# A change to a kernel

A Trainium2 kernel in Tile. Each change is traced through the code before it is run; then its result is given, and at the end why.

## The inputs

From the reference program:

~~~python
D_MODEL = 2048
BATCH = 1
SEQ = 256
DEPTH = 1
D_MIX = D_MODEL
MLSTM_WIDTH = D_MIX // 2
MLSTM_HEADS = 4
MLSTM_HEAD_DIM = MLSTM_WIDTH // MLSTM_HEADS
MLSTM_CHUNK = 128
CONV_WIDTH = 4
S5_WIDTH = D_MIX - MLSTM_WIDTH
S5_GROUP = 16
S5_GROUPS = S5_WIDTH // S5_GROUP
S5_STATE = 64
S5_DT_MIN = 1e-3
S5_DT_MAX = 1e-1
PEER_HEADS = 8
PEER_NKEYS = 128
PEER_EXPERTS = PEER_NKEYS * PEER_NKEYS
PEER_TOPK = 16
PEER_QDIM = 256
PEER_BLOCK = 128
RMS_EPS = 1e-6
N_IN = 4 * MLSTM_WIDTH + 2 * MLSTM_HEADS + S5_WIDTH
HEAD_DIM = 128
SB_HEADS = 6
SB_BLOCK = 128
DIL_GROUPS = ((128, 1), (512, 4), (2048, 16))
DIL_HEADS_PER_GROUP = 2
DIL_HEADS = DIL_HEADS_PER_GROUP * len(DIL_GROUPS)
GLA_HEADS = 4
GLA_DK = 128
GLA_DV = 256
GLA_GATE_RANK = 16
GLA_GATE_TAU = 16.0
GLA_CHUNK = 64
N_BRANCH = 3
D_FF = -(-8 * D_MODEL // (3 * 256)) * 256
N_MOD = 6
EPS = 1e-6
SB_W = SB_HEADS * HEAD_DIM
DIL_W = DIL_HEADS * HEAD_DIM
DIL_OUT_W = DIL_HEADS_PER_GROUP * HEAD_DIM
def setup_inputs(seed=0):
    out = dict(first_inputs(seed))
    for name, value in second_inputs(seed + 1).items():
        if name != "x":
            out[name + "_2"] = value
    return out
def setup_inputs(seed=0):
    import zlib
    import numpy as np
    out = dict(_drawn_inputs(seed))
    spreads = {}
    factors = {'s5_lambda_re': 47.088,
     'norm1_gain_2': 8.0,
     'norm2_gain_2': 8.0,
     'sb_q_gain_2': 34.215,
     'sb_k_gain_2': 30.419,
     'dil_q_gain_2': 8.0,
     'dil_k_gain_2': 8.0,
     'b_gla_a_2': 8.0,
     'gla_out_gain_2': 8.0}
    for name, (base, spread) in spreads.items():
        noise = np.random.default_rng([zlib.crc32(name.encode()), seed]).standard_normal(out[name].shape)
        drawn = base * np.exp(spread * noise) if base else spread * noise
        out[name] = __import__('jax').numpy.asarray(drawn.astype(out[name].dtype))
    for name, factor in factors.items():
        out[name] = (out[name] * factor).astype(out[name].dtype)
    return out
~~~

## The kernel

This version passes the check below. Parts that the changes do not touch are left out, as marked.

~~~python
import math
from contextlib import ExitStack, contextmanager
import numpy as np
import concourse.bass as bass
import concourse.bacc as bacc
import concourse.tile as tile
from concourse import mybir
from concourse.bass_utils import run_bass_kernel_spmd
F32 = mybir.dt.float32
F32R = mybir.dt.float32r
BF16 = mybir.dt.bfloat16
I32 = mybir.dt.int32
# ... lines 13 to 15 left out
OP = mybir.AluOpType
# ... lines 17 to 19 left out
D = 2048
T = 256
# ... lines 22 to 30 left out
ADA = 80, 160
# ... lines 32 to 64 left out
        return z.reshape(128, -1)
    dt = np.broadcast_to(a["s5_log_dt"][0][:, None], (64, 64))
    o["s5p"] = np.concatenate([gp(a["s5_lambda_re"][0]), gp(a["s5_lambda_im"][0]), gp(dt),
                               gp(a["s5_b_re"][0]), gp(a["s5_b_im"][0]),
                               gp(a["s5_c_re"][0].transpose(0, 2, 1)), gp(a["s5_c_im"][0].transpose(0, 2, 1))], axis=1)
    o["s5d"] = rows(a["s5_d"][0].reshape(2, 4, 8, 16).transpose(1, 0, 2, 3))
    glu = a["s5_glu_w"][0].reshape(8, 8, 16, 2, 16)
    bd = np.zeros((8, 16, 8, 2, 8, 16), glu.dtype)
    for g8 in range(8):
        bd[g8, :, :, :, g8, :] = glu[:, g8].transpose(1, 0, 2, 3)
    o["glu"] = bd.reshape(128, 8 * 2 * 128)
    o["w_out"] = pack(a["w_out"][0], [512] * 4)
    o["wq"] = pack(a["peer_wq"][0], [512] * 4)
    o["subk"] = a["peer_subkeys"][0].transpose(2, 0, 1).reshape(128, 256)
    o["peer_u"] = pack(a["peer_u"][0].T, [512] * 32)
    o["peer_v"] = a["peer_v"][0]
    o["fg_row"] = rows(a["final_g"])
    o["c"] = a["c_2"]
    o["w_ada"] = a["w_ada_2"][0].T
    w = a["w_in_2"][0]
    cut = np.cumsum([768] * 6 + [512, 512, 1024, 1024, 16])
    sq, sk, sv, dq, dk, dv, gq, gk, gv, gr, ga, gates = np.split(w, cut, axis=1)
    o["w_in_2"] = pack(np.concatenate([ga, gq, gk, gv, sq, sk, sv, dq, dk, dv, gr], axis=1), W2_TILES)
    gates = gates.reshape(D, 3, 4, 512)
    o["w_gates"] = pack(np.concatenate([gates[:, b, n] for n in range(4) for b in range(3)], axis=1), [512] * 12)
    o["w_br"] = np.concatenate([pack(a[f"w_br_{b}_2"][0], [512] * 4) for b in ("sb", "dil", "gla")])
    o["w_out_2"] = pack(a["w_out_2"][0], [512] * 4)
    wf = a["w_ffn_in_2"][0].reshape(D, 2, 22, 256).transpose(0, 2, 1, 3).reshape(D, -1)
    o["w_ffn_in"] = pack(wf, [512] * 22)
    o["w_ffn_out"] = pack(a["w_ffn_out_2"][0], [512] * 4)
    hg = [cols(a[f"{n}_2"][0]) for n in ("sb_q_gain", "sb_k_gain", "dil_q_gain", "dil_k_gain", "gla_out_gain")]
    o["vecs2"] = np.concatenate([cols(a["norm1_gain_2"][0]), cols(a["norm2_gain_2"][0]), cols(a["b_ada_2"][0])] + hg,
                                axis=1)
    o["w_gla_a"] = a["w_gla_a_2"][0]
    o["b_gla_a"] = rows(a["b_gla_a_2"][0])
    return {k: np.ascontiguousarray(v) for k, v in o.items()}
def later(f):
    yield from f()
class Kern:
    def __init__(self, tc, A, ctx):
        self.tc, self.nc, self.A, self.ctx = tc, tc.nc, A, ctx
        self.side = [[], [], []]
        self.GB, self.heads = {}, set()
    def pool(self, name, bufs=1, space=None):
        return self.ctx.enter_context(self.tc.tile_pool(name=name, bufs=bufs, space=space) if space is not None
                                      else self.tc.tile_pool(name=name, bufs=bufs))
    def dump(self, name, ap):
        if name in self.A:
            self.nc.sync.dma_start(self.A[name], ap)
    def add_side(self, gen, q=0):
        self.side[q].append(gen)
    def step(self, n=1):
        for q in self.side:
            for _ in range(n):
                while q:
                    try:
                        next(q[0])
# ... lines 122 to 129 stand in the diff
        self.c = c = self.pool("const")
        self.act = self.pool("act")
        self.psG = self.pool("psg", 4, PSUM)
        self.psS = self.pool("pss", 4, PSUM)
        self.dram = self.pool("dram", 1, DRAM)
        jp = c.tile([128, 128], I32, name="jp")
        nc.gpsimd.iota(jp, pattern=[[1, 128]], base=0, channel_multiplier=-1)
        self.ident = c.tile([128, 128], F32, name="ident")
        nc.vector.tensor_scalar(self.ident, jp, 0.0, None, op0=OP.is_equal)
        self.tri = c.tile([128, 128], F32, name="tri")
        nc.vector.tensor_scalar(self.tri, jp, 0.0, None, op0=OP.is_ge)
        self.ones = c.tile([128, 128], F32, name="ones")
        nc.vector.memset(self.ones, 1.0)
        self.jp = jp
        self.iota = c.tile([128, 128], F32, name="iota")
        nc.gpsimd.iota(self.iota, pattern=[[1, 128]], base=0, channel_multiplier=0,
                       allow_small_or_imprecise_dtypes=True)
        self.macc = c.tile([128, 192], F32, name="macc")
        self.vecs = c.tile([128, 8 * 16], F32, name="vecs")
    def bank(self):
        return self.psS.tile([128, 512], F32, name="b")
    @contextmanager
    def stream(self, raws, sc, splits):
        old = getattr(self, "st", None), getattr(self, "stp", None)
        with self.tc.tile_pool(name="stream", bufs=1) as st:
            self.st, self.stp = st, (raws, sc, splits)
            yield
        self.st, self.stp = old
    def raw(self, src, n):
        r = self.st.tile([128, RC], F32, name="raw", bufs=self.stp[0])
        self.nc.sync.dma_start(r[:, :n], src)
        return r
    def split(self, r, n):
        nc = self.nc
        _, sc, bufs = self.stp
        h = self.st.tile([128, sc], F32R, name="wh", bufs=bufs)
        l = self.st.tile([128, sc], F32R, name="wl", bufs=bufs)
        nc.scalar.activation(h[:, :n], r, AF.Copy)
        nc.vector.tensor_tensor(l[:, :n], r, h[:, :n].bitcast(F32), op=OP.subtract)
        return h, l
    def gemm(self, wname, widths, KT, xh, xl, cb, steps=1, base=0, ks=None):
        nc, w = self.nc, self.A[wname]
        off = base
        ka, kb = ks or (0, KT)
        sc = self.stp[1]
        for i, wn in enumerate(widths):
            P = [self.psG.tile([128, 512], F32, name="g") for _ in range(2)]
            per = RC // wn
            sub = max(1, sc // wn)
            for k0 in range(ka, kb, per):
                kn = min(per, kb - k0)
                r = self.raw(bass.AP(tensor=w.tensor, offset=w.offset + off + 128 * k0 * wn,
                                     ap=[[kn * wn, 128], [1, kn * wn]]), kn * wn)
                for j0 in range(0, kn, sub):
                    jn = min(sub, kn - j0)
                    h, l = self.split(r[:, j0 * wn:(j0 + jn) * wn], jn * wn)
                    for j in range(jn):
# ... lines 187 to 202 left out
    def rsqrt(self, pool, v, name, bufs):
        V = self.nc.vector
# ... lines 205 to 208 left out
        for _ in range(3):
# ... lines 210 to 221 left out
    def load(self, p, src):
        ss = p.tile([128, 2, 4], F32, name="lss")
        X = []
# ... lines 225 to 237 left out
    def norm_T(self, X, r, xh, xl, work, gain, shift=None):
        nc, V = self.nc, self.nc.vector
        for q in range(4):
# ... lines 241 to 245 left out
            for k2 in range(2):
# ... lines 247 to 250 left out
                for i in range(2):
# ... lines 252 to 254 left out
                    if shift is None:
                        nc.scalar.activation(xh[:, k], pi, AF.Copy, scale=g)
                        V.scalar_tensor_tensor(xl[:, k], pi, g, xh[:, k].bitcast(F32), op0=OP.mult, op1=OP.subtract)
                    else:
                        nc.scalar.activation(v[:, i], pi, AF.Identity, scale=g, bias=shift[:, k:k + 1])
# ... lines 260 to 262 left out
    def s5_params(self, p):
# ... lines 264 to 269 left out
        def sm():
            n[0] += 1
            return p.tile([128, 32], F32, name=f"s5s{n[0]}")
        V = nc.vector
        dt, mag, th = sm(), sm(), sm()
        nc.scalar.activation(dt, ldt, AF.Exp)
        V.tensor_tensor(mag, lre, dt, op=OP.mult)
        V.tensor_tensor(th, lim, dt, op=OP.mult)
        nc.scalar.activation(mag, mag, AF.Exp)
        MAGIC = 12582912.0
        k = sm()
        V.tensor_scalar(k, th, 1.0 / (2 * math.pi), MAGIC, op0=OP.mult, op1=OP.add)
        V.tensor_scalar(k, k, MAGIC, None, op0=OP.subtract)
# ... lines 283 to 289 left out
        ab = sm()
# ... lines 291 to 295 left out
        sn, cs = sm(), sm()
        nc.scalar.activation(sn, th, AF.Sin)
        nc.scalar.activation(cs, ab, AF.Sin, scale=-1.0, bias=hp)
        V.tensor_tensor(ar, mag, cs, op=OP.mult)
        V.tensor_tensor(ai, mag, sn, op=OP.mult)
        den, t1, t2, fr, fi, am = sm(), sm(), sm(), sm(), sm(), sm()
        V.tensor_tensor(den, lre, lre, op=OP.mult)
        V.tensor_tensor(t1, lim, lim, op=OP.mult)
        V.tensor_tensor(den, den, t1, op=OP.add)
        V.reciprocal(den, den)
        V.tensor_scalar(am, ar, 1.0, None, op0=OP.subtract)
        yield
        V.tensor_tensor(t1, am, lre, op=OP.mult)
        V.tensor_tensor(t2, ai, lim, op=OP.mult)
        V.tensor_tensor(t1, t1, t2, op=OP.add)
        V.tensor_tensor(fr, t1, den, op=OP.mult)
        V.tensor_tensor(t1, ai, lre, op=OP.mult)
        V.tensor_tensor(t2, am, lim, op=OP.mult)
        V.tensor_tensor(t1, t1, t2, op=OP.subtract)
        V.tensor_tensor(fi, t1, den, op=OP.mult)
# ... lines 316 to 351 left out
        nc, V, q5 = self.nc, self.nc.vector, self.s5
# ... lines 353 to 408 left out
        nc, V = self.nc, self.nc.vector
# ... lines 410 to 432 left out
    def s5_states(self, p):
        E, Vt = self.nc.gpsimd, self.Vt
        S = self.S = p.tile([128, 32, 2, 32], F32, name="s5b")
        a8r, a8i = self.a8
        E.memset(S[:, 0], 0.0)
        for c in range(31):
            t1 = p.tile([128, 2, 32], F32, name="s5t1", bufs=2)
            t2 = p.tile([128, 2, 32], F32, name="s5t2", bufs=2)
            E.tensor_tensor(t1, a8r, S[:, c], op=OP.mult)
            E.tensor_tensor(t2, a8i, S[:, c, ::-1, :], op=OP.mult)
            E.tensor_tensor(t1, t1, Vt[:, c], op=OP.add)
            E.tensor_tensor(S[:, c + 1], t1, t2, op=OP.add)
            if c % 2:
                yield
        for _ in range(12):
            yield
    def s5_out(self, p, q, yg):
        nc, V, q5 = self.nc, self.nc.vector, self.s5
# ... lines 451 to 490 left out
    def s5_glu(self, p, yg, ys):
        nc, V = self.nc, self.nc.vector
# ... lines 493 to 500 left out
        for _ in range(20):
# ... lines 502 to 527 left out
    def mlstm_gates(self, p, gt):
        nc, V = self.nc, self.nc.vector
# ... lines 530 to 533 left out
        nc.scalar.activation(e, e, AF.Exp, scale=-1.0)
        nc.scalar.activation(e, e, AF.Ln, bias=1.0)
        V.tensor_scalar(lf, x, 0.0, None, op0=OP.min)
        V.tensor_tensor(lf, lf, e, op=OP.subtract)
# ... lines 538 to 555 left out
        V.tensor_scalar(mu, mu, 0.0, None, op0=OP.max)
# ... lines 557 to 560 left out
        nc.scalar.activation(w0, w0, AF.Exp)
        self.m0, self.w0 = m0, w0
        cm = p.tile([128, 128], F32, name="mg_cm")
        V.tensor_scalar(cm, self.jp, 0.0, NEG, op0=OP.is_gt, op1=OP.mult)
        self.cm = cm
        yield
    def mlstm_head(self, p, h, qT, kT, V1, hm):
        nc, V = self.nc, self.nc.vector
        for _ in range(2):
            yield
        hh = h % 2
        qh = [qT[:, 2 * hh + i] for i in range(2)]
        kh = [kT[:, 2 * hh + i] for i in range(2)]
# ... lines 574 to 577 left out
        for i in range(2):
            b = self.bank()
            nc.tensor.matmul(b[:, :257], kw[:, i * 128:(i + 1) * 128], V1[:, 0, hh], start=True, stop=True)
            nc.scalar.activation(C0[:, i], b[:, :257], AF.Copy)
        yield
        for c in range(2):
# ... lines 584 to 586 left out
            sm = p.tile([128, 8], F32, name="ml_sm", bufs=2)
            M, em, si, den, rc, ss = (sm[:, i:i + 1] for i in range(6))
            V.tensor_reduce(M, rm, axis=AX.X, op=OP.max)
            a = self.mg_a[:, 0, c * 4 + h:c * 4 + h + 1]
            if c:
                V.tensor_tensor(M, M, self.m0[:, h:h + 1], op=OP.max)
                V.tensor_tensor(si, self.m0[:, h:h + 1], M, op=OP.subtract)
                nc.scalar.activation(si, si, AF.Exp)
# ... lines 595 to 598 left out
            nc.scalar.activation(em, em, AF.Exp, scale=-1.0)
            V.tensor_scalar(M, M, -1.0, None, op0=OP.mult)
            nc.scalar.activation(rm, rm, AF.Exp, bias=M)
# ... lines 602 to 610 left out
            nc.tensor.matmul(b[:, :257], wt, V1[:, c, hh], start=True, stop=True)
            num = p.tile([128, 257], F32, name="ml_num", bufs=2)
            if c:
# ... lines 614 to 616 left out
                nc.scalar.activation(num, b2[:, :257], AF.Copy, scale=si)
# ... lines 618 to 632 left out
    def phase_a(self):
        nc, V, A = self.nc, self.nc.vector, self.A
        with ExitStack() as ex:
            xh = self.act.tile([128, KD, T], F32R, name="xh")
            xl = self.act.tile([128, KD, T], F32R, name="xl")
            with self.tc.tile_pool(name="pa0", bufs=1) as p0:
                nc.gpsimd.dma_start(self.vecs, A["vecs"])
                X, _, r = self.load(p0, A["x"])
# ... lines 641 to 648 left out
            self.add_side(self.s5_params(s5))
            self.add_side(later(lambda: self.s5_taps(s5, 0)))
# ... lines 651 to 663 left out
            self.add_side(self.s5_all(s5, uT, ys))
            self.add_side(self.mlstm_gates(mp, gt), 1)
# ... lines 666 to 669 left out
            def cb(i, P):
                half, kind = divmod(i, 4)
                if kind == 3:
# ... lines 673 to 675 left out
                    return self.add_side(fin(half, og), 1)
# ... lines 677 to 689 left out
                for n in range(4):
# ... lines 691 to 693 left out
                    nc.scalar.activation(y, zp[:, n, 0:T], AF.Copy, scale=cw(0))
# ... lines 695 to 698 left out
                if kind:
                    for h in range(2):
                        self.add_side(self.mlstm_head(mp, half * 2 + h, cur[1], cur[2], cur[0], hm), 1 + h)
            def fin(half, og):
                while not {2 * half, 2 * half + 1} <= self.heads:
# ... lines 704 to 709 left out
            while self.side[0]:
                self.step()
            X = [self.xx.tile([128, D], F32, name=f"X{tb}") for tb in range(2)]
# ... lines 713 to 720 left out
            def mix_hm():
                for q in range(2):
                    for tb in range(2):
# ... lines 724 to 726 left out
                        for n in range(4):
# ... lines 728 to 730 left out
                            nc.scalar.activation(mix_h[:, k, t], bn, AF.Copy, scale=g)
# ... lines 732 to 734 left out
            self.add_side(mix_hm(), 1)
# ... lines 736 to 739 left out
    def mixer_out(self, X, mix_h, mix_l):
        nc, V, A = self.nc, self.nc.vector, self.A
# ... lines 742 to 753 left out
        self.drain()
# ... lines 755 to 757 left out
    def ada(self, cr, j0, j1, every=1):
        nc = self.nc
        nc.gpsimd.dma_start(cr, bass.AP(tensor=self.A["c"].tensor, offset=self.A["c"].offset, ap=[[0, 128], [1, D]]))
        for _ in range(4):
            yield
        nc.scalar.activation(cr, cr, AF.Silu)
        for _ in range(6):
            yield
        w = self.A["w_ada"]
        for j in range(j0, j1):
# ... lines 768 to 771 left out
            for _ in range(every):
                yield
    def peer_scores(self, p, w, xh, xl):
        nc, V, A = self.nc, self.nc.vector, self.A
# ... lines 776 to 790 left out
        def cb(i, P):
            for tb in range(2):
# ... lines 793 to 803 left out
                self.add_side(tops(i, tb, sc))
        self.gemm("wq", [512] * 4, KD, xh, xl, cb)
    def peer_choose(self, w, off):
        nc, V = self.nc, self.nc.vector
        i1T, i2T, wT = self.i1T, self.i2T, self.wT
        for tb in range(2):
# ... lines 810 to 854 left out
            nc.scalar.activation(tv, tv, AF.Exp)
# ... lines 856 to 864 left out
    def peer_u(self, p, AT, xh, xl):
        nc, V = self.nc, self.nc.vector
# ... lines 867 to 882 left out
        self.drain()
    def peer_gates(self, AT):
        nc, V, E = self.nc, self.nc.vector, self.nc.gpsimd
# ... lines 886 to 888 left out
        for t0 in range(0, T, 4):
            b = self.bank()
            for n in range(2):
# ... lines 892 to 895 left out
                E.tensor_tensor(O2[:, n], O2[:, n], bc(self.wT), op=OP.mult)
# ... lines 897 to 912 left out
    def peer_v(self, p, AT, steps=1):
        nc, V = self.nc, self.nc.vector
# ... lines 915 to 940 left out
        self.drain()
        return P
    def peer(self, xh, xl):
        nc, V, A = self.nc, self.nc.vector, self.A
# ... lines 945 to 947 left out
        with self.tc.tile_pool(name="pu", bufs=1) as pu:
# ... lines 949 to 958 left out
            self.add_side(self.peer_choose(w, off))
            self.add_side(self.peer_gates(AT))
# ... lines 961 to 969 left out
            self.add_side(self.ada(z[:, 0], 0, ADA[0], 3), 1)
            P = self.peer_v(pu, AT, steps=1)
        def final_norm(p, p0):
            X = [p0.tile([128, D], F32, name="adac"), p.tile([128, D], F32, name="X1")]
# ... lines 974 to 1003 left out
        V = self.nc.vector
# ... lines 1005 to 1011 left out
        V = self.nc.vector
        m = self.mod(3 * i + 1)
        V.tensor_scalar(m, m, 1.0, None, op0=OP.add)
# ... lines 1015 to 1024 left out
    def masks(self, p):
        nc, V = self.nc, self.nc.vector
# ... lines 1027 to 1033 left out
        V.tensor_scalar(self.tris, jp, 0.0, None, op0=OP.is_lt)
# ... lines 1035 to 1042 left out
        for g, dil in enumerate((1, 4, 16)):
            m = p.tile([128, 384], F32, name="w0", bufs=2)
            V.tensor_scalar(m, df, 0.0, NEG, op0=OP.is_lt, op1=OP.mult)
            if 128 * dil < T:
                m2 = p.tile([128, 384], F32, name="w1", bufs=2)
                V.tensor_scalar(m2, df, 128.0 * dil, NEG, op0=OP.is_gt, op1=OP.mult)
                V.tensor_tensor(m, m, m2, op=OP.add)
            if dil > 1:
                mi = p.tile([128, 384], I32, name="w2", bufs=2)
                V.tensor_scalar(mi, di, dil - 1, None, op0=OP.bitwise_and)
                m2 = p.tile([128, 384], F32, name="w1", bufs=2)
                V.tensor_copy(m2, mi)
                V.tensor_scalar(m2, m2, 0.0, NEG, op0=OP.is_gt, op1=OP.mult)
                V.tensor_tensor(m, m, m2, op=OP.add)
            yield
            for hh in range(2):
                slope = 2.0 ** (-8.0 * (2 * g + hh + 1) / 6.0)
                b = p.tile([128, 384], F32, name=f"dbias{g}{hh}")
                V.scalar_tensor_tensor(b, df, -float(np.float32(slope)), m, op0=OP.mult, op1=OP.add)
                self.dbias.append(b)
            yield
        ii = p.tile([128, 128], I32, name="w0", bufs=2)
        nc.gpsimd.iota(ii, pattern=[[1, 128]], base=0, channel_multiplier=0)
        jj = p.tile([128, 128], I32, name="w1", bufs=2)
        nc.gpsimd.iota(jj, pattern=[[0, 128]], base=0, channel_multiplier=1)
        V.tensor_tensor(ii, ii, jj, op=OP.bitwise_xor)
        xf = p.tile([128, 128], F32, name="w2", bufs=2)
        V.tensor_copy(xf, ii)
        m2 = p.tile([128, 128], F32, name="w1", bufs=2)
        V.tensor_scalar(m2, jp, 0.0, 1000.0, op0=OP.is_lt, op1=OP.mult)
        V.tensor_tensor(xf, xf, m2, op=OP.add)
        self.glm = []
        glm = self.pb.tile([128, 7, 128], U8, name="t", bufs=3)
        for lv in range(-1, 6):
            m = glm[:, lv + 1]
            V.tensor_scalar(m, xf, float(2 ** (lv + 1)), None, op0=OP.is_lt)
            self.glm.append(m)
        V.tensor_copy(self.tri64, self.tri)
        V.memset(self.tri64[0:64, 64:128], 0.0)
        yield
    def headnorm(self, p, s, n):
        nc, V = self.nc, self.nc.vector
        sq = p.tile([128, 512], F32, name="hsq")
        nc.scalar.activation(sq[:, :n * 128], s, AF.Square)
        ss = p.tile([128, n], F32, name="hss", bufs=2)
        V.tensor_reduce(ss, sq[:, :n * 128].rearrange("p (h d) -> p h d", h=n), axis=AX.X, op=OP.add)
        r = self.rstd(p, ss, 128, "hrs")
        sv = s.rearrange("p (h d) -> p h d", h=n)
        V.tensor_tensor(sv, sv, r[:, :, None].to_broadcast([128, n, 128]), op=OP.mult)
    def sb_head(self, p, h):
        nc, V = self.nc, self.nc.vector
        q, k = self.sbqk[:, h], self.sbqk[:, 6 + h]
        b = self.bank()
        nc.tensor.matmul(b[:, 0:256], k[:, 0:128], q, start=True, stop=False, skip_group_check=True)
        nc.tensor.matmul(b[:, 256:384], k[:, 128:256], q[:, 128:256], start=False, stop=True, skip_group_check=True)
        z = p.tile([128, 384], F32, name="w0", bufs=2)
        e = p.tile([128, 384], F32, name="w1", bufs=2)
        lb = p.tile([128, 384], F32, name="w2", bufs=2)
        nc.scalar.activation(z, b[:, :384], AF.Copy, scale=128.0 ** -0.5)
# ... lines 1102 to 1108 stand in the diff
        b = self.bank()
# ... lines 1110 to 1116 stand in the diff
        v = self.vsb
        b = self.bank()
        vs = lambda tb: v[:, tb, h * 128:(h + 1) * 128]
        nc.tensor.matmul(b[:, 0:256], vs(0), lb[:, 0:256], start=True, stop=False, skip_group_check=True)
        nc.tensor.matmul(b[:, 128:256], vs(1), lb[:, 256:384], start=False, stop=True, skip_group_check=True)
        self.put_ob(h, slice(0, 256), b[:, 0:256])
        yield
    def put_ob(self, k, t, src, scale=None):
        nc, V = self.nc, self.nc.vector
        h, l = self.obh[:, k, t], self.obl[:, k, t]
        if scale is None:
            nc.scalar.activation(h, src, AF.Copy)
            V.tensor_tensor(l, src, h.bitcast(F32), op=OP.subtract)
        else:
            nc.scalar.activation(h, src, AF.Copy, scale=scale)
            V.scalar_tensor_tensor(l, src, scale, h.bitcast(F32), op0=OP.mult, op1=OP.subtract)
    def dil_pair(self, p, hh):
        nc, V = self.nc, self.nc.vector
        E, sm = [], p.tile([128, 3, 2], F32, name="dsm")
        e3 = [p.tile([128, 2, 384], F32, name=f"w{i}", bufs=2) for i in range(3)]
        lse = p.tile([128, 3, 2], F32, name="dlse")
        for g in range(3):
            hd = 2 * g + hh
            q, k = self.dqk[:, hd], self.dqk[:, 6 + hd]
            b = self.bank()
            nc.tensor.matmul(b[:, 0:128], q[:, 0:128], k[:, 0:128], start=True, stop=False, skip_group_check=True)
            nc.tensor.matmul(b[:, 128:384], q[:, 128:256], k, start=False, stop=True, skip_group_check=True)
            e = e3[g][:, 0]
            V.scalar_tensor_tensor(e, b[:, :384], 128.0 ** -0.5, self.dbias[hd], op0=OP.mult, op1=OP.add)
            m = p.tile([128, 2], F32, name="dmx", bufs=2)
            for tb, s in enumerate((slice(0, 128), slice(128, 384))):
                V.tensor_reduce(m[:, tb:tb + 1], e[:, s], axis=AX.X, op=OP.max)
            nm = p.tile([128, 2], F32, name="dnm", bufs=2)
            V.tensor_scalar(nm, m, -1.0, None, op0=OP.mult)
            for tb, s in enumerate((slice(0, 128), slice(128, 384))):
                nc.scalar.activation(e[:, s], e[:, s], AF.Exp, bias=nm[:, tb:tb + 1], accum_out=sm[:, g, tb:tb + 1])
            nc.scalar.activation(lse[:, g], sm[:, g], AF.Ln)
            V.tensor_tensor(lse[:, g], lse[:, g], m, op=OP.add)
            E.append(e)
            yield
        m = p.tile([128, 2], F32, name="dmm")
        V.tensor_tensor(m, lse[:, 0], lse[:, 1], op=OP.max)
        V.tensor_tensor(m, m, lse[:, 2], op=OP.max)
        V.tensor_tensor(lse, lse, m[:, None, :].to_broadcast([128, 3, 2]), op=OP.subtract)
        nc.scalar.activation(lse, lse, AF.Exp)
        V.tensor_tensor(m, lse[:, 0], lse[:, 1], op=OP.add)
        V.tensor_tensor(m, m, lse[:, 2], op=OP.add)
        V.tensor_tensor(sm, sm, m[:, None, :].to_broadcast([128, 3, 2]), op=OP.mult)
        V.reciprocal(sm, sm)
        V.tensor_tensor(sm, sm, lse, op=OP.mult)
        yield
        pts = []
        for g in range(3):
            e = E[g]
            for tb, s in enumerate((slice(0, 128), slice(128, 384))):
                V.tensor_scalar(e[:, s], e[:, s], sm[:, g, tb:tb + 1], None, op0=OP.mult)
            b = self.transpose4([e[:, i * 128:(i + 1) * 128] for i in range(3)])
            pt = e3[g][:, 1]
            nc.scalar.activation(pt, b[:, :384], AF.Copy)
            pts.append(pt)
            yield
        o = self.bank()
        for g in range(3):
            vs = lambda tb: self.vdil[:, tb, (2 * g + hh) * 128:(2 * g + hh + 1) * 128]
            nc.tensor.matmul(o[:, 0:256], vs(0), pts[g][:, 0:256], start=g == 0, stop=False, skip_group_check=True)
            nc.tensor.matmul(o[:, 128:256], vs(1), pts[g][:, 256:384], start=False, stop=g == 2, skip_group_check=True)
        self.put_ob(6 + hh, slice(0, 256), o[:, 0:256])
        yield
    def gla(self, p, aT):
        nc, V, E = self.nc, self.nc.vector, self.nc.gpsimd
        wa = p.tile([16, 512], F32, name="T5")
        nc.gpsimd.dma_start(wa, self.A["w_gla_a"])
        ba = p.tile([128, 512], F32, name="hsq")
        nc.gpsimd.dma_start(ba, self.A["b_gla_a"])
        C = self.gqk[:, 8:12]
        for tb in range(2):
            b = self.bank()
            nc.tensor.matmul(b, aT[:, tb * 128:(tb + 1) * 128], wa, start=True, stop=True)
            x = p.tile([128, 512], F32, name="w0", bufs=2)
            e = p.tile([128, 512], F32, name="w1", bufs=2)
            V.tensor_tensor(x, b, ba, op=OP.add)
            V.scalar_tensor_tensor(e, x, -1.0, x, op0=OP.mult, op1=OP.min)
            nc.scalar.activation(e, e, AF.Exp)
            nc.scalar.activation(e, e, AF.Ln, bias=1.0)
            V.scalar_tensor_tensor(x, x, 0.0, e, op0=OP.min, op1=OP.subtract)
            V.tensor_scalar(x, x, 1.0 / 16, None, op0=OP.mult)
            yield
            b = self.bank()
            for h in range(4):
                nc.tensor.matmul(b[:, h * 128:(h + 1) * 128], x[:, h * 128:(h + 1) * 128], self.tri64,
                                 start=h == 0, stop=h == 3, skip_group_check=True)
            nc.scalar.activation(C[:, :, tb * 128:(tb + 1) * 128], b.rearrange("p (h t) -> p h t", h=4), AF.Copy)
            yield
        q, k = self.gqk[:, 0:4], self.gqk[:, 4:8]
        SC = p.tile([128, 3, 4, 128], F32, name="gSC")
        caus = self.tri[:, None, :].to_broadcast([128, 4, 128])
        def pairs(blocks, qe, ke, mask):
            for bi, (jb, ib) in blocks:
                b = self.bank()
                for h in range(4):
                    nc.tensor.matmul(b[:, h * 128:(h + 1) * 128], ke[:, h, jb * 128:(jb + 1) * 128],
                                     qe[:, h, ib * 128:(ib + 1) * 128], start=h == 0, stop=h == 3,
                                     skip_group_check=True)
                bv = b.rearrange("p (h i) -> p h i", h=4)
                if mask is None:
                    nc.scalar.activation(SC[:, bi], bv, AF.Copy)
                elif mask is caus:
                    V.tensor_tensor(SC[:, bi], bv, caus, op=OP.mult)
                else:
                    V.copy_predicated(SC[:, bi], mask[:, None, :].to_broadcast([128, 4, 128]), bv)
        diag = ((0, (0, 0)), (1, (1, 1)))
        C4 = C.rearrange("p h (n c) -> p h n c", c=64)
        for lv in (7, 6, 5, 4, 3, 2, 1, 0):
            Dt = p.tile([128, 4, T], F32, name="w0", bufs=2)
            qe = p.tile([128, 4, T], F32, name="w1", bufs=2)
            ke = p.tile([128, 4, T], F32, name="w2", bufs=2)
            if lv < 6:
                hb = 2 ** lv
                for h in range(4):
# ... lines 1236 to 1242 stand in the diff
                lefts = (0, 2) if lv == 6 else (0, 1)
                for n in range(4):
                    if n in lefts:
                        V.tensor_tensor(D4[:, :, n], last(n), C4[:, :, n], op=OP.subtract)
                        if lv == 7 and n == 0:
                            V.tensor_tensor(D4[:, :, n], D4[:, :, n], last(1), op=OP.add)
                    elif lv == 7 and n == 3:
# ... lines 1250 to 1256 stand in the diff
            yield
            if lv == 7:
                pairs(((2, (0, 1)),), qe, ke, None)
            else:
                pairs(diag, qe, ke, caus if lv == 6 else self.glm[lv + 1])
            yield
        pairs(diag, q, k, self.glm[0])
        yield
        self.o_gla = []
        for h in range(4):
            for ib in range(2):
                b = self.bank()
                v = lambda jb: self.vgla[:, jb, h * 256:(h + 1) * 256]
                if ib:
                    nc.tensor.matmul(b[:, :256], SC[:, 2, h], v(0), start=True, stop=False)
                nc.tensor.matmul(b[:, :256], SC[:, ib, h], v(ib), start=not ib, stop=True)
                o = self.oG[:, ib, h * 256:(h + 1) * 256]
                sq = p.tile([128, 256], F32, name="w0", bufs=2)
                ss = p.tile([128, 1], F32, name="gss", bufs=2)
                nc.scalar.activation(sq, b[:, :256], AF.Square, accum_out=ss)
                r = self.rstd(p, ss, 256, "grs")
                V.tensor_scalar(o, b[:, :256], r, None, op0=OP.mult)
                yield
    def gla_out(self, half, rg):
        nc, V = self.nc, self.nc.vector
        for tb in range(2):
            z = self.oG[:, tb, half * 512:(half + 1) * 512]
            V.tensor_tensor(z, z, rg[:, tb], op=OP.mult)
            b = self.transpose4([z[:, n * 128:(n + 1) * 128] for n in range(4)])
            for n in range(4):
                self.put_ob(8 + half * 4 + n, slice(tb * 128, tb * 128 + 128), b[:, n * 128:(n + 1) * 128],
                            self.v2[:, 132 + n % 2:133 + n % 2])
            yield
    def phase_c(self, get_x):
        nc, V, A = self.nc, self.nc.vector, self.A
        tp = self.tc.tile_pool
        self.xp = self.pool("xp")
        x2d = self.dram.tile([T, D], F32, name="x2d")
        self.modulation()
        with ExitStack() as ex2:
            with tp(name="pn", bufs=1) as pn:
                X, r1, r2 = get_x(pn, self.xp)
                xh = self.act.tile([128, KD, T], F32R, name="xh")
                xl = self.act.tile([128, KD, T], F32R, name="xl")
                self.norm_T(X, r2, xh, xl, pn, self.gain(0), self.mod(0))
                for tb in range(2):
                    for hf in range(2):
                        s = slice(hf * RC, (hf + 1) * RC)
                        x2 = pn.tile([128, RC], F32, name="x2", bufs=2)
                        nc.scalar.activation(x2, X[tb][:, s], AF.Copy, scale=r1[:, tb:tb + 1])
                        nc.gpsimd.dma_start(x2d[tb * 128:(tb + 1) * 128, s], x2)
            with ExitStack() as ex:
                w = ex.enter_context(tp(name="pat", bufs=1))
                self.obh = w.tile([128, 16, T], F32R, name="obh")
                self.obl = w.tile([128, 16, T], F32R, name="obl")
                self.gqk = w.tile([128, 12, T], F32, name="T1")
                self.vgla = w.tile([128, 2, 1024], F32, name="T2")
                self.oG = w.tile([128, 2, 1024], F32, name="oG")
                aT = self.pb.tile([16, T], F32, name="t", bufs=3)
                self.add_side(self.masks(w))
                def heads(P, n, dst, h0, gains):
                    for tb in range(2):
                        s = self.pb.tile([128, 512], F32, name="e", bufs=2)
                        nc.scalar.activation(s[:, :n * 128], P[tb][:, :n * 128], AF.Copy)
                        self.headnorm(w, s[:, :n * 128], n)
                        b = self.transpose4([s[:, i * 128:(i + 1) * 128] for i in range(n)])
                        for i in range(n):
                            nc.scalar.activation(dst[:, h0 + i, tb * 128:(tb + 1) * 128], b[:, i * 128:(i + 1) * 128],
                                                 AF.Copy, scale=gains(h0 + i))
                sbg = lambda h: self.v2[:, 128 + h // 6:129 + h // 6]
                dlg = lambda h: self.v2[:, 130 + h // 6:131 + h // 6]
                def qk_cols(P, c0, n, h0, scale):
                    for tb in range(2):
                        s = self.pb.tile([128, 512], F32, name="e", bufs=2)
                        nc.scalar.activation(s[:, :n * 128], P[tb][:, c0:c0 + n * 128], AF.Copy, scale=scale)
                        b = self.transpose4([s[:, i * 128:(i + 1) * 128] for i in range(n)])
                        V.tensor_copy(self.gqk[:, h0:h0 + n, tb * 128:(tb + 1) * 128],
                                      b[:, :n * 128].rearrange("p (h t) -> p h t", h=n))
                def cb(i, P):
                    if i == 0:
                        for tb in range(2):
                            s = w.tile([128, 16], F32, name="pga", bufs=2)
                            V.tensor_copy(s, P[tb][:, 0:16])
                            b = self.bank()
                            nc.tensor.transpose(b[0:16, 0:128], s, self.ident)
                            V.tensor_copy(aT[:, tb * 128:(tb + 1) * 128], b[0:16, 0:128])
                        qk_cols(P, 16, 2, 0, 128.0 ** -0.5)
                    elif i == 1:
                        qk_cols(P, 0, 2, 2, 128.0 ** -0.5)
                    elif i == 2:
                        qk_cols(P, 0, 4, 4, 1.0)
                    elif i < 5:
                        for tb in range(2):
                            nc.scalar.activation(self.vgla[:, tb, (i - 3) * 512:(i - 2) * 512], P[tb], AF.Copy)
                        if i == 4:
                            self.add_side(self.gla(w, aT))
                    elif i < 8:
                        if i == 5:
                            self.sbqk = w.tile([128, 12, T], F32, name="T3")
                            self.vsb = w.tile([128, 2, 768], F32, name="vsb")
                        heads(P, 4, self.sbqk, 4 * (i - 5), sbg)
                    elif i < 10:
                        wd = 512 if i == 8 else 256
# ... lines 1360 to 1366 stand in the diff
                            self.vdil = w.tile([128, 2, 768], F32, name="T2")
                        heads(P, 4, self.dqk, 4 * (i - 10), dlg)
                    elif i < 15:
                        wd = 512 if i == 13 else 256
                        for tb in range(2):
                            nc.scalar.activation(self.vdil[:, tb, (i - 13) * 512:(i - 13) * 512 + wd], P[tb][:, :wd],
# ... lines 1373 to 1379 stand in the diff
                        rg = self.rg[:, i - 15]
                        for tb in range(2):
                            nc.scalar.activation(rg[:, tb], P[tb], AF.Silu)
                        self.add_side(self.gla_out(i - 15, rg))
                self.adat = self.xp.tile([128, D], F32, name="adac")
                self.add_side(self.ada(self.adat, ADA[0], ADA[1], 3), 1)
                self.gemm("w_in_2", W2_TILES, KD, xh, xl, cb)
                yh = yl = None
                bases = (0, 768 * D, 1024 * D)
                yb = []
                for n in range(4):
                    gates = w.tile([128, 2, 3, 512], F32, name=("T1", "T3")[n % 2])
                    def cb_g(i, P):
                        for tb in range(2):
# ... lines 1394 to 1400 stand in the diff
                        def cb_b(i, P):
                            for tb in range(2):
                                g = gates[:, tb, br]
                                y = yb[n // 2][:, n % 2 * 2 + tb]
                                if br == 0:
                                    V.tensor_tensor(y, g, P[tb], op=OP.mult)
                                else:
                                    V.tensor_tensor(g, g, P[tb], op=OP.mult)
                                    nc.gpsimd.tensor_tensor(y, y, g, op=OP.add)
                        self.gemm("w_br", [512], kn, self.obh[:, k0:k0 + kn], self.obl[:, k0:k0 + kn], cb_b,
                                  base=bases[br] + n * kn * 128 * 512)
                yh = self.act.tile([128, KD, T], F32R, name="xh")
                yl = self.act.tile([128, KD, T], F32R, name="xl")
                for n in range(4):
                    for tb in range(2):
                        t = slice(tb * 128, tb * 128 + 128)
                        b = self.transpose4([yb[n // 2][:, n % 2 * 2 + tb, i * 128:(i + 1) * 128] for i in range(4)])
                        bv = b.rearrange("p (k t) -> p k t", k=4)
                        nc.scalar.activation(yh[:, 4 * n:4 * n + 4, t], bv, AF.Copy)
                        V.tensor_tensor(yl[:, 4 * n:4 * n + 4, t], bv, yh[:, 4 * n:4 * n + 4, t].bitcast(F32),
                                        op=OP.subtract)
            px = ex2.enter_context(tp(name="px2", bufs=1))
            X = [px.tile([128, D], F32, name=f"X{tb}") for tb in range(2)]
# ... lines 1424 to 1429 stand in the diff
                    for tb in range(2):
                        s = slice(i * 512, (i + 1) * 512)
                        y = p.tile([128, 512], F32, name="oy", bufs=2)
                        V.tensor_tensor(y, gr[:, s], P[tb], op=OP.mult)
                        V.tensor_tensor(X[tb][:, s], X[tb][:, s], y, op=OP.add)
                        self.sumsq(p, ss[:, tb, i:i + 1], X[tb][:, s])
                self.gemm("w_out_2", [512] * 4, KD, yh, yl, cb_o)
                xh = self.act.tile([128, KD, T], F32R, name="xh")
                xl = self.act.tile([128, KD, T], F32R, name="xl")
                self.norm_T(X, self.norm_r(p, ss), xh, xl, p, self.gain(1), self.mod(3))
                for tb in range(2):
                    self.dump(f"d_x{tb}", X[tb])
            with tp(name="pf", bufs=1) as p:
                fh = p.tile([128, FT, T], F32R, name="fh")
                fl = p.tile([128, FT, T], F32R, name="fl")
                def cb_f(i, P):
                    for tb in range(2):
                        t = slice(tb * 128, tb * 128 + 128)
                        s = p.tile([128, 256], F32, name="fs", bufs=2)
                        nc.scalar.activation(s, P[tb][:, 0:256], AF.Silu)
                        V.tensor_tensor(s, s, P[tb][:, 256:512], op=OP.mult)
                        b = self.transpose4([s[:, n * 128:(n + 1) * 128] for n in range(2)])
                        bv = b[:, :256].rearrange("p (k t) -> p k t", k=2)
                        h = fh[:, 2 * i:2 * i + 2, t]
                        nc.scalar.activation(h, bv, AF.Copy)
                        V.tensor_tensor(fl[:, 2 * i:2 * i + 2, t], bv, h.bitcast(F32), op=OP.subtract)
                self.add_side(self.ada(self.adat, ADA[1], 192, 4), 1)
                self.gemm("w_ffn_in", [512] * 22, KD, xh, xl, cb_f)
                self.drain()
                gr = self.gate_row(p, 1)
                def cb_z(i, P):
                    for tb in range(2):
                        s = slice(i * 512, (i + 1) * 512)
                        y = p.tile([128, 512], F32, name="oy", bufs=2)
                        V.tensor_tensor(y, gr[:, s], P[tb], op=OP.mult)
                        V.tensor_tensor(y, X[tb][:, s], y, op=OP.add)
                        nc.gpsimd.dma_start(A["out"][tb * 128:(tb + 1) * 128, s], y)
                self.gemm("w_ffn_out", [512] * 4, FT, fh, fl, cb_z)
def build(tc, A, phases="abc"):
    with ExitStack() as ctx:
        k = Kern(tc, A, ctx)
        k.setup()
        k.h1d = k.dram.tile([T, D], F32, name="h1d")
        k.pb = ctx.enter_context(tc.tile_pool(name="pb", bufs=1))
        ctx.enter_context(k.stream(4, 512, 4))
        if phases == "c":
            for _ in k.ada(k.act.tile([128, D], F32, name="xl"), 0, ADA[0]):
                pass
            def X(p, _):
                return k.load(p, A["x2"])
        else:
            with tc.tile_pool(name="xx", bufs=1) as k.xx:
                if "a" in phases:
                    X, ss = k.phase_a()
                    if phases == "a":
                        return k.dump("out", k.h1d)
                    r = k.norm_r(k.xx, ss)
                else:
                    X, _, r = k.load(k.xx, A["h1"])
# ... lines 1489 to 1494 left out
            X = k.peer(xh, xl)
        if "c" in phases:
            k.phase_c(X)
        else:
            with tc.tile_pool(name="pz", bufs=1) as p:
                X, r, _ = X(p, p)
# ... lines 1501 to 1504 left out
def kernel(**inputs):
    arrays = layout(inputs)
    nc = bacc.Bacc("TRN2", target_bir_lowering=False, num_devices=1)
    A = {k: nc.dram_tensor(f"in_{k}", v.shape, mybir.dt.from_np(v.dtype), kind="ExternalInput").ap()
         for k, v in arrays.items()}
    A["out"] = nc.dram_tensor("out_0", (T, D), F32, kind="ExternalOutput").ap()
# ... lines 1511 to 1514 left out
~~~

## The check

Each version is built for the chip and then run in the instruction-level simulator with its race detector on. The run must end, and the outputs must be finite and agree with the reference within bounds. A version can fail by a data race, a semaphore race, a deadlock, NaN or inf, wrong values, a read of memory that it has not written, or a refusal by the build. The simulator fills memory that was never written with NaN and refuses most reads of bytes that still belong to an earlier tile. Tile gives a tile its slot at its first write; tiles of one tag take their slots in the order in which the code first writes them, while other ready work may be reordered; a deadlock over slots is found when the kernel is built.

## Change 1, to the kernel above

~~~diff
--- before.py
+++ after.py
@@ -122,8 +122,8 @@
                         break
                     except StopIteration:
                         q.pop(0)
-    def drain(self):
-        while any(self.side):
+    def drain(self, qs=(0, 1, 2)):
+        while any(self.side[q] for q in qs):
             self.step()
     def setup(self):
         nc = self.nc
@@ -1102,7 +1102,8 @@
         V.scalar_tensor_tensor(e, z, -1.0, z, op0=OP.mult, op1=OP.min)
         nc.scalar.activation(e, e, AF.Exp)
         nc.scalar.activation(e, e, AF.Ln, bias=1.0)
-        yield
+        for _ in range(2):
+            yield
         V.scalar_tensor_tensor(lb, z, 0.0, e, op0=OP.min, op1=OP.subtract)
         V.tensor_tensor(z, lb, z, op=OP.subtract)
         V.tensor_tensor(z, z, self.sbm, op=OP.mult)
@@ -1110,7 +1111,8 @@
         nc.tensor.matmul(b[:, 0:256], self.tris, z[:, 0:256], start=True, stop=False, skip_group_check=True)
         nc.tensor.matmul(b[:, 128:256], self.ones, z[:, 256:384], start=False, stop=False, skip_group_check=True)
         nc.tensor.matmul(b[:, 256:384], self.tris, z[:, 256:384], start=False, stop=True, skip_group_check=True)
-        yield
+        for _ in range(2):
+            yield
         V.tensor_tensor(lb, lb, b[:, :384], op=OP.add)
         nc.scalar.activation(lb, lb, AF.Exp)
         V.tensor_tensor(lb, lb, self.sbm, op=OP.mult)
@@ -1236,7 +1238,7 @@
                     cv = C[:, h].rearrange("p (n c) -> p n c", c=2 * hb)
                     V.tensor_tensor(Dt[:, h].rearrange("p (n c) -> p n c", c=2 * hb), cv,
                                     cv[:, :, hb - 1:hb].to_broadcast([128, T // (2 * hb), 2 * hb]), op=OP.subtract)
-                V.scalar_tensor_tensor(Dt, Dt, -1.0, Dt, op0=OP.mult, op1=OP.min)
+                nc.scalar.activation(Dt, Dt, AF.Abs)
             else:
                 D4 = Dt.rearrange("p h (n c) -> p h n c", c=64)
                 last = lambda n: C4[:, :, n, 63:64].to_broadcast([128, 4, 64])
@@ -1250,7 +1252,7 @@
                         V.tensor_tensor(D4[:, :, n], C4[:, :, n], last(2), op=OP.add)
                     else:
                         V.tensor_copy(D4[:, :, n], C4[:, :, n])
-            nc.scalar.activation(Dt, Dt, AF.Exp)
+            nc.scalar.activation(Dt, Dt, AF.Exp, scale=-1.0 if lv < 6 else 1.0)
             yield
             V.tensor_tensor(qe, q, Dt, op=OP.mult)
             E.tensor_tensor(ke, k, Dt, op=OP.mult)
@@ -1360,7 +1362,7 @@
                         for tb in range(2):
                             nc.scalar.activation(self.vsb[:, tb, (i - 8) * 512:(i - 8) * 512 + wd], P[tb][:, :wd], AF.Copy)
                         for h in (range(4), range(4, 6))[i - 8]:
-                            self.add_side(self.sb_head(w, h))
+                            self.add_side(self.sb_head(w, h), h % 2 * 2)
                     elif i < 13:
                         if i == 10:
                             self.dqk = w.tile([128, 12, T], F32, name="T1")
@@ -1373,7 +1375,7 @@
                                                  AF.Copy)
                         if i == 14:
                             for hh in range(2):
-                                self.add_side(self.dil_pair(w, hh))
+                                self.add_side(self.dil_pair(w, hh), hh * 2)
                     else:
                         if i == 15:
                             self.rg = w.tile([128, 2, 2, 512], F32, name="T3")
@@ -1394,7 +1396,7 @@
                             nc.scalar.activation(gates[:, tb, i], P[tb], AF.Sigmoid)
                     self.gemm("w_gates", [512] * 3, KD, xh, xl, cb_g, base=n * 3 * D * 512)
                     if n == 0:
-                        self.drain()
+                        self.drain((0, 2))
                         yb = [w.tile([128, 4, 512], F32, name=nm) for nm in ("T2", "oG")]
                         self.dump("d_ob", self.obh.rearrange("p a b -> p (a b)").bitcast(F32))
                     for br, (k0, kn) in enumerate(((0, 6), (6, 2), (8, 8))):
@@ -1424,6 +1426,7 @@
             for tb in range(2):
                 nc.gpsimd.dma_start(X[tb], x2d[tb * 128:(tb + 1) * 128])
             with tp(name="po", bufs=1) as p:
+                self.drain()
                 gr = self.gate_row(p, 0)
                 ss = p.tile([128, 2, 4], F32, name="xss")
                 def cb_o(i, P):
~~~

### Trace

1. The hunks, in order.
 - `drain(qs=(0, 1, 2))`: the loop condition covers the chosen queues. `step()` still advances all three.
 - `sb_head`: each of the first two `yield`s becomes two. Tiles `z`, `e`, `lb` (tags `w0`, `w1`, `w2`, bufs=2) and one `b` bank live longer.
 - `gla`, `lv < 6`: the vector negate/min becomes `AF.Abs` in place on `Dt`.
 - `gla`: `AF.Exp` gains `scale=-1.0` for `lv < 6`.
 - `cb`, i = 8, 9: head h goes to queue `h % 2 * 2`, so 0 or 2.
 - `cb`, i = 14: `dil_pair(w, hh)` goes to queue `hh * 2`. Tags `dsm`, `dlse`, `dmx`, `dnm`, `dmm`, `w0`..`w2`, `b`.
 - n = 0 in the gates loop: `self.drain((0, 2))`, leaving queue 1 (`ada`) unfinished.
 - `po`: a full `self.drain()` before `gate_row(p, 0)`.

2. Abs and Exp. The old value was min(-D, D) = -|D|, then exp. The new one is |D|, then exp(-1.0·|D|). For D = -3 both give exp(-3); for D = 0 both give 1. For `lv` 6 and 7 the scale is 1.0 and `Dt` is unchanged. The Trainium skill's page on ScalarE activation LUTs states `func(scale * in + bias)` and names abs as filler in every set, so the operands are legal. `Dt` is fully written for all four h before the Abs. Closed by `scale=-1.0 if lv < 6 else 1.0`.

3. Drain of queue 1. Does anything between the n = 0 drain and the new one need `ada`'s columns? The printed readers there are the `w_br` and `w_gates` products, the transposes to `yh`/`yl`, and the loads of `X`; none names `self.mod` or `gate_row`. `self.adat` is in `self.xp`, which outlives `w`. `gate_row(p, 0)`, then `gain(1)` and `mod(3)`, come after the new `drain()`. The body of `ada` at 768 to 771 is left out, but it receives no pool from `w`. The step closes on the placement of `self.drain()` ahead of `gr = self.gate_row(p, 0)`.

4. Names made by `masks` for queue 2. Odd heads in queue 2 read `self.sbm` and `self.tris`. `masks` was put in queue 0 before the GEMM and has 1 + 6 or so printed yields (some lines left out); the heads appear at i = 8, after nine weight tiles of K depth 16. The number of steps per tile is in left-out lines 187 to 202. However, `gla` sits behind `masks` and has likely been stepped past its reads of `gqk` (tag `T1`, one slot) before i = 10 writes `dqk` in the same slot; it starts at i = 4. Its reads of `gqk` reach step 4 + 24 + 1 = 29, so five tiles give about 29 steps or more. `masks` has therefore likely ended well before i = 8.

5. Queue lengths for the heads. A generator with k yields costs k steps, because `StopIteration` pops and goes on to the next one at once. Old: 6 heads × 3 = 18 steps in queue 0. New: queue 0 has heads 0, 2, 4 = 15 steps behind any remainder of `gla` (37 in all), and queue 2 has heads 1, 3, 5 = 15 steps. `sbqk` (`T3`) must be read before `rg` is written at i = 15; each queue is shorter than the old one, so this gets easier.

6. Slots of `w0`, `w1`, `w2` with two queues. `gla` at one level holds one of each, and `sb_head` holds one of each. The previous level's `Dt` sees its last use in the multiplies into `qe` and `ke`, and `qe`, `ke` in `pairs`, before the next level writes. The peak is two of each against bufs=2. Two `sb_head`s also give two of each. Banks: each head holds one `b` over two yields, plus short ones from `gla` or `transpose4`; the live peak is three of four. With slots taken from the free ones, this closes.

7. `dil_pair` in two queues. The tiles made once per pair are `sm = p.tile([128, 3, 2], F32, name="dsm")` and `lse = p.tile([128, 3, 2], F32, name="dlse")`, with no `bufs`. Their pool is `w = ex.enter_context(tp(name="pat", bufs=1))`. So `dsm` has one slot and `dlse` has one slot. Do the two pairs overlap?

8. Both are added in the same `cb` at i = 14. From i = 8 to i = 14 there are six more tiles, which by step 4 give about 35 steps or more. Queue 0 needs at most a short `gla` tail plus 15, and queue 2 needs 15. Both queues are then empty, and the next `step()` runs pair 0's first part and then pair 1's first part. A pair takes 3 + 1 + 3 + 1 = 8 steps, so only a lag of some 7 steps would separate them.

9. The first step by hand. Pair 0, g = 0: the Exp with `accum_out=sm[:, g, tb:tb + 1]` first-writes `dsm` (A), and Ln first-writes `dlse` (A). Pair 1, g = 0: it writes its `w0`, `dmx` and `dnm`, then its Exp needs a `dsm` slot. A is still to be written for g = 1, 2 and read as late as `V.tensor_scalar(e[:, s], e[:, s], sm[:, g, tb:tb + 1], ...)` for g = 2, at pair 0's step 7. Pair 1's Exp therefore waits for pair 0's later instructions.

10. Can the builder avoid this by issuing pair 0's later work first, since other ready work may be reordered? Tags `dmx` and `dnm` have two slots and are first written in code order, alternating between pairs.
 - #1 pair 0 g0: runs, then frees.
 - #2 pair 1 g0: `nm` is read by the blocked Exp and `m` by the blocked `lse` add, so both slots stay held.
 - #3 pair 0 g1: takes the other slot, runs, frees.
 - #4 pair 1 g1: takes it; its Exp also writes the blocked `sm`, so it stays held.
 - #5 pair 0 g2: both slots belong to pair 1. They free only after pair 1 gets `dsm`, which needs pair 0 to finish, which needs #5.
 The cycle stands even with free reordering. In strict order it closes earlier, at pair 1's first Exp on the ScalarE queue, which the Trainium skill's PSUM page describes as strict FIFO.

11. Could the old code meet this? There pair 1 followed pair 0 in queue 0, so A was dead before the second `dsm` was written. The single slot fits that order only.

12. `put_ob` for the pairs and heads: `k` = h or 6 + hh, disjoint columns of `obh`/`obl`. `vdil` is read before `yb` takes `T2`, guarded by `drain((0, 2))`. Nothing further arises here.

13. Weighing. The arithmetic, the masks and the moved drain close. The fault is the pair of interleaved `dil_pair` generators over one-slot `dsm` and `dlse`, with `dmx`/`dnm` closing the cycle under any reordering. It involves slot waits, which are resolved when the kernel is built, ahead of any value being computed. The forecast is a deadlock over slots; the remaining doubt is the unseen step count that sets the overlap.

Verdict before the run: it deadlocks (chance of passing: 4 in 100).

### Result

The version deadlocked.

~~~text
DeadlockException: Deadlock detected!
Tile dsm_23345 (needed by I-23359, InstActivation from kernel.py::1154) is waiting for a slot of tag 'dsm' (without tag= or offset=, a tile's tag is its name) of pool 'pat' (bufs=1); all of that tag's slots are held by dsm_23324.
Tile dmx_23437 (needed by I-23438, InstTensorReduce from kernel.py::1150) is waiting for a slot of tag 'dmx' (without tag= or offset=, a tile's tag is its name) of pool 'pat' (bufs=2); all of that tag's slots are held by dmx_23354, dmx_23402.
Tile T2_24468 (needed by I-24541, InstTensorTensor from kernel.py::1408) is waiting for a slot of tag 'T2' (without tag= or offset=, a tile's tag is its name) of pool 'pat' (bufs=1); all of that tag's slots are held by T2_22361.
Tile wh_24597 (needed by I-24599, InstActivation from kernel.py::167) is waiting for a slot of tag 'wh' (without tag= or offset=, a tile's tag is its name) of pool 'stream' (bufs=4); all of that tag's slots are held by wh_24547, wh_24557, wh_24575, wh_24585.
Tile raw_24693 (needed by I-24694, InstDMACopy from kernel.py::160) is waiting for a slot of tag 'raw' (without tag= or offset=, a tile's tag is its name) of pool 'stream' (bufs=4); all of that tag's slots are held by raw_24595, raw_24620, raw_24642, raw_24671.
If the tiles on a line above must be live at the same time, raise bufs= for their tag or give some of them another tag.
  line 1514, in kernel: with tile.TileContext(nc) as tc:
~~~

## Why change 1 failed

Another version passed the same check. Against the failing version:

~~~diff
--- before.py
+++ after.py
@@ -1134,9 +1134,9 @@
             V.scalar_tensor_tensor(l, src, scale, h.bitcast(F32), op0=OP.mult, op1=OP.subtract)
     def dil_pair(self, p, hh):
         nc, V = self.nc, self.nc.vector
-        E, sm = [], p.tile([128, 3, 2], F32, name="dsm")
+        E, sm = [], p.tile([128, 3, 2], F32, name="dsm", bufs=2)
         e3 = [p.tile([128, 2, 384], F32, name=f"w{i}", bufs=2) for i in range(3)]
-        lse = p.tile([128, 3, 2], F32, name="dlse")
+        lse = p.tile([128, 3, 2], F32, name="dlse", bufs=2)
         for g in range(3):
             hd = 2 * g + hh
             q, k = self.dqk[:, hd], self.dqk[:, 6 + hd]
@@ -1156,7 +1156,7 @@
             V.tensor_tensor(lse[:, g], lse[:, g], m, op=OP.add)
             E.append(e)
             yield
-        m = p.tile([128, 2], F32, name="dmm")
+        m = p.tile([128, 2], F32, name="dmm", bufs=2)
         V.tensor_tensor(m, lse[:, 0], lse[:, 1], op=OP.max)
         V.tensor_tensor(m, m, lse[:, 2], op=OP.max)
         V.tensor_tensor(lse, lse, m[:, None, :].to_broadcast([128, 3, 2]), op=OP.subtract)
~~~

The change sends the two `dil_pair` generators to different queues with `hh * 2`. One `step()` advances both, so their code alternates. Each makes `sm` as `name="dsm"` in pool `pat`, where `bufs=1` leaves one slot.

Pair 0's first Exp takes it with `accum_out`. Pair 0 still reads that tile in its last `V.tensor_scalar(e[:, s], ...)`, so pair 1's Exp, I-23359, waits for `dsm_23324`. Pair 1's `m` tiles stay held, because the later add into `lse` cannot run. The holders `dmx_23354` and `dmx_23402` are likely pair 1's g = 0 and g = 1, and `dmx_23437` pair 0's g = 2. Pair 0 then needs a `dmx` slot that only pair 1 can free, and pair 1 needs pair 0's `dsm`. The waits on `T2`, `wh` and `raw` follow from this.

The deciding rule comes from the stated slot order and the message: tiles of one tag are first written in code order and share `bufs` slots.

`bufs=2` on `dsm` and `dlse` cures it, since two pairs are live. By the code `dlse` alone would close a like cycle (not run): it lives past the joint Exp, to `V.tensor_tensor(sm, sm, lse, op=OP.mult)`. `dmm` is made and last read between two yields, so its second slot is not needed for this cycle. Before the change both pairs sat in one queue, and pair 0 ended first.

On a chip. The build stops while the instructions are being ordered, so no program exists and nothing reaches a chip.

The trace in hindsight. Steps 7 to 10 decided it. Step 10's order, two `dmx` slots held by pair 1 while pair 0's g = 2 waits, fits the three `dmx` ids in the message.

Step 4 is false in "five tiles give about 29 steps". `gla` is added in the callback for i = 4 and `dqk` is written in the one for i = 10, which spans six tiles, 5 to 10. That suggests only at least about 5 steps a tile, so step 8's "about 35 steps or more" is supported only as about 29 or more. By that count ten tiles give only about 48 steps or more against 37 + 15 = 52 in queue 0, so "Both queues are then empty" was not proved. Both steps also rest on left-out `gemm` lines. Step 7 is incomplete where it gives `sm` and `lse` as the tiles made once per pair with no `bufs`: `m` with `name="dmm"` is a third. It does not cross a `yield`, so the forecast does not change. The message settles the doubt: the pairs did overlap. No second fault was named.

To carry over. When generators that ran one after another in one queue are moved to separate queues, list every tile each holds across a `yield` and compare the live copies with `bufs`. Then follow the shared multi-slot tags, such as `dmx`, to see whether reordering can let the first generator finish.
